# A change to a kernel

A Trainium2 kernel in raw Bass. Each change is traced through the code before it is run; then its result is given, and at the end why.

## The inputs

From the reference program:

~~~python
D_MODEL = 2048
BATCH = 1
SEQ = 512
DEPTH = 1
ATTN_HEADS = 8
ATTN_QK_DIM = 64
ATTN_V_DIM = 2 * ATTN_QK_DIM
ATTN_QK_WIDTH = ATTN_HEADS * 2 * ATTN_QK_DIM
ATTN_WIDTH = ATTN_HEADS * ATTN_V_DIM
Q_BLOCK = 128
MLSTM_HEADS = 4
MLSTM_QK_DIM = 128
MLSTM_V_DIM = 256
MLSTM_QK_WIDTH = MLSTM_HEADS * MLSTM_QK_DIM
MLSTM_WIDTH = MLSTM_HEADS * MLSTM_V_DIM
CONV_WIDTH = 4
CHUNK = 64
N_MEM = 256
CROSS_HEADS = 4
CROSS_HEAD_DIM = 128
CROSS_WIDTH = CROSS_HEADS * CROSS_HEAD_DIM
D_FF = 4 * D_MODEL
EPS = 1e-6
IN_WIDTHS = (ATTN_QK_WIDTH, ATTN_QK_WIDTH, ATTN_WIDTH, 2 * MLSTM_QK_WIDTH, MLSTM_WIDTH, MLSTM_WIDTH, MLSTM_HEADS, MLSTM_HEADS, D_MODEL, D_MODEL)
IN_WIDTH = sum(IN_WIDTHS)
kernel_name = "hybrid_diffattn_mlstm_gated_block"
_drawn_inputs = setup_inputs
def setup_inputs(seed: int = 0) -> dict:
    key = jax.random.key(seed)
    ks = iter(jax.random.split(key, 40))
    f32 = jnp.float32
    def normal(shape, scale):
        return jax.random.normal(next(ks), shape, f32) * scale
    def gain(shape):
        return 1.0 + normal(shape, 0.02)
    L = DEPTH
    return {
        "x": normal((BATCH, SEQ, D_MODEL), 1.0),
        "mem": normal((BATCH, N_MEM, D_MODEL), 1.0),
        "norm_mix": gain((L, D_MODEL)),
        "w_in": normal((L, D_MODEL, IN_WIDTH), D_MODEL ** -0.5),
        "b_igate": normal((L, MLSTM_HEADS), 0.1),
        "b_fgate": jnp.broadcast_to(jnp.linspace(3.0, 6.0, MLSTM_HEADS, dtype=f32), (L, MLSTM_HEADS)) + normal((L, MLSTM_HEADS), 0.1),
        "conv_w": normal((L, CONV_WIDTH, 2 * MLSTM_QK_WIDTH), CONV_WIDTH ** -0.5),
        "conv_b": normal((L, 2 * MLSTM_QK_WIDTH), 0.02),
        "lam_q1": normal((L, ATTN_QK_DIM), 0.1),
        "lam_k1": normal((L, ATTN_QK_DIM), 0.1),
        "lam_q2": normal((L, ATTN_QK_DIM), 0.1),
        "lam_k2": normal((L, ATTN_QK_DIM), 0.1),
        "attn_norm": gain((L, ATTN_V_DIM)),
        "mlstm_norm": gain((L, MLSTM_WIDTH)),
        "w_attn_br": normal((L, ATTN_WIDTH, D_MODEL), ATTN_WIDTH ** -0.5),
        "w_mlstm_br": normal((L, MLSTM_WIDTH, D_MODEL), MLSTM_WIDTH ** -0.5),
        "w_out": normal((L, D_MODEL, D_MODEL), D_MODEL ** -0.5),
        "norm_cross": gain((L, D_MODEL)),
        "norm_mem": gain((L, D_MODEL)),
        "w_cq": normal((L, D_MODEL, CROSS_WIDTH), D_MODEL ** -0.5),
        "w_ckv": normal((L, D_MODEL, 2 * CROSS_WIDTH), D_MODEL ** -0.5),
        "w_co": normal((L, CROSS_WIDTH, D_MODEL), CROSS_WIDTH ** -0.5),
        "norm_mlp": gain((L, D_MODEL)),
        "w_up": normal((L, D_MODEL, D_FF), D_MODEL ** -0.5),
        "w_down": normal((L, D_FF, D_MODEL), D_FF ** -0.5),
        "norm_final": gain((D_MODEL,)),
    }
def setup_inputs(seed=0):
    import zlib
    import numpy as np
    out = dict(_drawn_inputs(seed))
    spreads = {}
    factors = {'norm_mix': 3.127,
     'b_igate': 64.0,
     'conv_b': 8.0,
     'lam_k1': 8.0,
     'lam_q2': 8.0,
     'attn_norm': 7.312,
     'mlstm_norm': 8.0,
     'norm_cross': 8.0,
     'norm_mem': 8.0,
     'norm_mlp': 9.848,
     'norm_final': 7.45}
    for name, (base, spread) in spreads.items():
        noise = np.random.default_rng([zlib.crc32(name.encode()), seed]).standard_normal(out[name].shape)
        drawn = base * np.exp(spread * noise) if base else spread * noise
        out[name] = __import__('jax').numpy.asarray(drawn.astype(out[name].dtype))
    for name, factor in factors.items():
        out[name] = (out[name] * factor).astype(out[name].dtype)
    return out
~~~

## The kernel

This version passes the check below. Parts that the changes do not touch are left out, as marked.

~~~python
import math
from contextlib import ExitStack
import numpy as np
import concourse.bass as bass
from concourse import mybir
F32 = mybir.dt.float32
F32R = mybir.dt.float32r
ACT = mybir.ActivationFunctionType
ALU = mybir.AluOpType
AX = mybir.AxisListType.X
P = 128
SEQ = 512
D = 2048
NT = SEQ // P
KD = D // P
MEM = 256
MT = MEM // P
HEADS = 8
QK = 64
MH = 4
MV = 256
CH = 4
CONV = 4
D_FF = 4 * D
EPS = 1e-6
# ... lines 26 to 34 stand in the diff
G_CKV, G_QK, G_V, G_GATE, G_MO, G_MQK, G_MV = 0, 8, 24, 32, 64, 72, 80
# ... lines 36 to 43 stand in the diff
    return 3 * blk - (2 if blk >= 2 else 0)
class Steps:
    def __init__(self, eng, sem):
        self.eng, self.sem, self.n, self.turn = eng, sem, 0, 0
    def __call__(self, ins):
# ... lines 49 to 51 left out
def hybrid_layer(nc, x, mem, norm_mix, w_in, b_igate, b_fgate, conv_w, conv_b, lam_q1, lam_k1, lam_q2, lam_k2,
                 attn_norm, mlstm_norm, w_attn_br, w_mlstm_br, w_out, norm_cross, norm_mem, w_cq, w_ckv, w_co,
                 norm_mlp, w_up, w_down, norm_final, out):
    ds = bass.ds
    KB = 1024
    NG = NT * MH
    def at(name, offset, shape, dt=F32):
        return nc.alloc_sbuf_tensor_at(name, shape, dt, offset=int(offset))
# ... lines 60 to 74 left out
    turn_mark = const("turn_mark", [P, 1])
# ... lines 76 to 82 left out
    prob_scale = const("prob_scale", [P, 1])
# ... lines 84 to 91 left out
    x_sums = const("x_sums", [P, NT, 4])
    c_sum, c_var, c_rs, c_scale, c_neg, m_sum, m_var, m_inv, f_sum, f_var, f_rs = (
# ... lines 94 to 97 left out
    RAW = cursor[0]
    V_MIX, V_MEM, V_CROSS, V_MLP, V_TAP, V_CB, V_ATT, V_ML, N_VEC = 0, 16, 32, 48, 64, 96, 104, 105, 113
    raw = [at(f"raw{s}", RAW + s * 8 * KB, [P, GR, BLK]) for s in range(4)]
    whi = [at(f"whi{s}", RAW + (32 + 8 * s) * KB, [P, GR, BLK], F32R) for s in range(2)]
    wlo = [at(f"wlo{s}", RAW + (48 + 8 * s) * KB, [P, GR, BLK], F32R) for s in range(2)]
    A = RAW + 64 * KB
    act_hi = at("act_hi", A, [P, KD, SEQ], F32R)
    act_lo = at("act_lo", A + 32 * KB, [P, KD, SEQ], F32R)
    x_junk = [at(f"x_junk{t}", A + t * 8 * KB, [P, D]) for t in range(NT)]
    mem_junk = [at(f"mem_junk{t}", A + (32 + t * 8) * KB, [P, D]) for t in range(MT)]
    vec_rows = at("vec_rows", A + 48 * KB, [P, P])
    hmT = at("hmT", A, [P, KD // 2, SEQ])
    moT = at("moT", A + 16 * KB, [P, KD // 2, SEQ])
    y1T = at("y1T", A + 32 * KB, [P, KD, SEQ])
    R = A + 64 * KB
    memT_hi = at("memT_hi", R, [P, KD, MEM], F32R)
# ... lines 114 to 121 stand in the diff
    R2 = R + 32 * KB
    xs = at("xs", R2, [P, NT, D])
# ... lines 124 to 137 left out
    S = R2 + 32 * KB + 256
    mem_sb = at("mem_sb", S + 4 * KB, [P, MT, D])
    junk = at("junk", S, [P, SEQ])
# ... lines 141 to 155 left out
    state = at("state", M0 + 3648, [P, MH, MV + 1])
    ysum = [at(f"ysum{b}", M0 + 2 * b * KB, [P, SEQ]) for b in range(2)]
# ... lines 158 to 168 stand in the diff
    gates_dram = nc.dram_tensor("gates_scratch", [10, P, 4 * SEQ], F32).ap()
    sem = nc.alloc_semaphore
    vec_loaded, lam_loaded, if_loaded, fin_loaded = (
        sem(n) for n in ("vec_loaded", "lam_loaded", "if_loaded", "fin_loaded"))
    mo_loaded = [sem(f"mo_loaded{a}") for a in range(2)]
    x_again = [sem(f"x_again{j}") for j in range(4)]
    x_loaded = [sem(f"x_loaded{t}") for t in range(NT)]
    m_loaded = [sem(f"m_loaded{t}") for t in range(MT)]
    raw_loaded = [sem(f"raw_loaded{s}") for s in range(4)]
    gate_loaded = [sem(f"gate_loaded{b}") for b in range(2)]
    gate_stored, out_stored = sem("gate_stored"), sem("out_stored")
    hi_ready, lo_ready, granule_used, bank_full = (sem(n) for n in ("hi_ready", "lo_ready", "granule_used", "bank_full"))
    bank_free = [sem(f"bank_free{m}") for m in range(4)]
    dve_step, act_step, pool_step = sem("dve_step"), sem("act_step"), sem("pool_step")
    pool_const, vec_full, vec_ready, mem_ss, mem_rs, rs_diag_ok, rs_row_full, rs_row_ok, memT_full, memT_hi_ok, memT_lo_ok = (
        sem(n) for n in ("pool_const", "vec_full", "vec_ready", "mem_ss", "mem_rs", "rs_diag_ok", "rs_row_full",
                         "rs_row_ok", "memT_full", "memT_hi_ok", "memT_lo_ok"))
    x_ss, x_rs, x_scaled, xT_full, xT_hi_ok, xT_lo_ok = (
        sem(n) for n in ("x_ss", "x_rs", "x_scaled", "xT_full", "xT_hi_ok", "xT_lo_ok"))
    lam_dots, lam_exp, lam_val, lam_full, neg_lam_ok = (
        sem(n) for n in ("lam_dots", "lam_exp", "lam_val", "lam_full", "neg_lam_ok"))
    qk_hi_ok, qk_ready, scores_full, max_ready, probs_ready, mix_ready, mixT_full, mixT_ready = (
        sem(n) for n in ("qk_hi_ok", "qk_ready", "scores_full", "max_ready", "probs_ready", "mix_ready", "mixT_full", "mixT_ready"))
    att_full, att_ms, att_rs, att_scaled, attT_full, att_hi, att_lo = (
        sem(n) for n in ("att_full", "att_ms", "att_rs", "att_scaled", "attT_full", "att_hi", "att_lo"))
    wif_hi_ok, wif_lo_ok, if_full, ifT_ready, if_cols_full, abs_ready, soft_ready, logf_ready, cum_full, u_ready, uT_full, cm_ready, cm_full = (
        sem(n) for n in ("wif_hi_ok", "wif_lo_ok", "if_full", "ifT_ready", "if_cols_full", "abs_ready", "soft_ready", "logf_ready", "cum_full",
                         "u_ready", "uT_full", "cm_ready", "cm_full"))
    pack_ready, weight_ready, conv_first, silu_exp, mqk_ready, vaug_ones = (
        sem(n) for n in ("pack_ready", "weight_ready", "conv_first", "silu_exp", "mqk_ready", "vaug_ones"))
    diag_ready, dqk_full, masked_ready, e_ready, w_ready, n_full, c_full, c_ready = (
        sem(n) for n in ("diag_ready", "dqk_full", "masked_ready", "e_ready", "w_ready", "n_full", "c_full", "c_ready"))
    inter_ready, den_ready, h_sq, h_rs_ok, h_ready, hT_full, hm_ready, hm_hi, hm_lo = (
        sem(n) for n in ("inter_ready", "den_ready", "h_sq", "h_rs_ok", "h_ready", "hT_full", "hm_ready", "hm_hi", "hm_lo"))
    ys_ready, y_hi, y_lo, x1_sq, c_stat, c_rs_ok, x1T_full, x1T_hi, x1T_lo = (
        sem(n) for n in ("ys_ready", "y_hi", "y_lo", "x1_sq", "c_stat", "c_rs_ok", "x1T_full", "x1T_hi", "x1T_lo"))
# ... lines 205 to 213 stand in the diff
        else:
            eng.wait_ge(granule_used, turn * per + (n_last + 1))
    def freed(blk, m, turn=0):
# ... lines 217 to 222 stand in the diff
    def rows(w):
        return w[0].rearrange("(k p) n -> p k n", p=P)
    w_in_v, w_abr_v, w_mbr_v, w_out_v = rows(w_in), rows(w_attn_br), rows(w_mlstm_br), rows(w_out)
    w_cq_v, w_ckv_v, w_co_v, w_up_v, w_down_v = rows(w_cq), rows(w_ckv), rows(w_co), rows(w_up), rows(w_down)
    def cols(k, n=P):
        return slice(k * n, (k + 1) * n)
# ... lines 229 to 231 left out
    def _(sp):
        def load(n, slot, src, turn=0, per=0):
            if n >= 4:
                sp.wait_ge(lo_ready, turn * per + (n - 3))
            sp.dma_start(raw[slot][:], src).then_inc(raw_loaded[slot], 16)
        for t in range(MT):
            sp.dma_start(mem_sb[:, t, :], mem_v[:, t, :]).then_inc(m_loaded[t], 16)
        for first, count, src in ((V_MIX, 16, norm_mix), (V_MEM, 16, norm_mem), (V_CROSS, 16, norm_cross),
                                  (V_MLP, 16, norm_mlp), (V_CB, 8, conv_b), (V_ATT, 1, attn_norm), (V_ML, 8, mlstm_norm)):
# ... lines 241 to 296 left out
        for g in range(2, 4):
            load(G_OUT + g, g, w_out_v[:, GR * g:GR * g + GR, 0:BLK])
            residual(g)
        wide_blocks(w_out_v, G_OUT, 0, 1, 4)
        for g in range(4):
# ... lines 302 to 321 stand in the diff
    def _(pool):
        step = Steps(pool, pool_step)
# ... lines 324 to 350 left out
        def inv_rms_loop(turns, sums, eps, var, out_ap, ready, done):
            base = step.n
            with pool.Fori(0, turns) as i:
                step.turn = i
                pool.wait_ge(ready, i + 1)
                step(nc.gpsimd.tensor_tensor(var[:], sums[:], eps[:], ALU.add))
                nc.gpsimd.tensor_tensor(out_ap[:], var[:], half_neg[:, 0:1], ALU.pow).then_inc(done, 1)
            step.turn, step.n = 0, base + turns
        inv_rms_loop(HEADS * NT, o_ms, eps_att, o_var, o_rs, att_ms, att_rs)
# ... lines 360 to 367 stand in the diff
        step = Steps(act, act_step)
        def split(n, turn=0, per=0):
            act.wait_ge(raw_loaded[n % 4], turn * (per * 4) + (n // 4 + 1) * 16)
            if n >= 2:
                act.wait_ge(granule_used, turn * per + (n - 1))
            nc.scalar.activation(whi[n % 2][:], raw[n % 4][:], ACT.Copy).then_inc(hi_ready, 1)
        def evac(blk, m, n_last, dst, src, turn=0, last_bank=3):
# ... lines 375 to 414 left out
        def score_operands_hi(h, first=False):
# ... lines 416 to 430 left out
        score_operands_hi(0, first=True)
# ... lines 432 to 441 left out
        def attention_head(h, first=False, last=False):
# ... lines 443 to 467 left out
        attention_head(0, first=True)
# ... lines 469 to 550 left out
        def squares(blk, m, j, done, before, turn=0):
            act.wait_ge(bank_free[m], freed(blk, m, turn))
            if before is not None:
                act.wait_ge(done, before)
            nc.scalar.activation(junk[:], xs[:, m, cols(j, BLK)], ACT.Square, accum_out=x_sums[:, m, j:j + 1]).then_inc(done, 1)
# ... lines 556 to 574 left out
        def cross_exponentials(h):
# ... lines 576 to 578 left out
            for t in range(NT):
                nc.scalar.activation(cprob[h % 2][:, t, :], score_bank(h, t // 2)[:, cols(t % 2, MEM)], ACT.Exp,
                                     bias=c_nm[:, h % 2, t:t + 1], scale=c_scale[:, t:t + 1],
                                     accum_out=c_den[:, h % 2, t:t + 1]).then_inc(cexp_ready, 1)
        cross_exponentials(0)
        evac(B_CQ, 3, G_CQ + 3, cqT[:, 3, :], acc[3][:])
        for h in range(CH):
# ... lines 586 to 589 left out
            if h + 2 < CH:
                cross_exponentials(h + 2)
            act.wait_ge(co_full, h + 1)
# ... lines 593 to 634 stand in the diff
        def split(n, turn=0, per=0):
            dve.wait_ge(hi_ready, turn * per + (n + 1))
            nc.vector.tensor_tensor(wlo[n % 2][:], raw[n % 4][:], whi[n % 2][:].bitcast(F32), ALU.subtract).then_inc(lo_ready, 1)
        def transposed_lo(k, hi_ok, bank, dst, hi, gain, done):
# ... lines 639 to 716 left out
        def attention_head(h, last=False):
# ... lines 718 to 749 left out
        step.n = base + HEADS * steps_per_head
# ... lines 751 to 990 left out
        for h in range(CH):
# ... lines 992 to 997 left out
            if h + 1 < CH:
                cross_normalize(h + 1)
# ... lines 1000 to 1007 stand in the diff
                wait_bank(dve, B_CO + j, m, G_CO + j)
                nc.vector.tensor_tensor(xs[:, m, cols(j, BLK)], acc[m][:], xs[:, m, cols(j, BLK)], ALU.add).then_inc(bank_free[m], 1)
        def mlp_scale():
            dve.wait_ge(x2_sq, 16)
# ... lines 1012 to 1075 stand in the diff
                    tile_input=None):
            hooks = hooks or {}
            for g in range(granules):
                for piece in hooks.get((g, 0), ()):
                    piece()
# ... lines 1081 to 1084 left out
                slot = (n + g) % 2
                for m in range(banks):
                    if g == 0 and blk + m > 0 and uses_before(blk, m) > 0:
                        pe.wait_ge(bank_free[m], turn * blk_per + uses_before(blk, m))
                    for k in range(GR):
# ... lines 1090 to 1092 left out
                        first, last = g == 0 and k == 0, g == granules - 1 and k == GR - 1
# ... lines 1094 to 1103 left out
        def features(a_hi, a_lo):
            return lambda m, k, s, i: (whi[s][:, i, cols(m)], wlo[s][:, i, cols(m)], a_hi[:, k, :], a_lo[:, k, :])
        def tokens(a_hi, a_lo):
            return lambda m, k, s, i: (a_hi[:, k, cols(m)], a_lo[:, k, cols(m)], whi[s][:, i, :], wlo[s][:, i, :])
# ... lines 1108 to 1117 left out
            def piece():
                if k == 3:
                    pe.wait_ge(vec_ready, 1)
                if k >= 4:
                    pe.wait_ge(memT_hi_ok, k - 3)
                    pe.wait_ge(memT_lo_ok, k - 3)
                transposes(mem_sb, MT, k, memT_full)
# ... lines 1125 to 1136 left out
        hooks = {(k // 4 - 2, k % 4 + 1): [memory_tile(k)] for k in range(8, KD)}
        hooks[2, 1] = [memory_scales]
        product(B_CKV, G_CKV, 4, features(memT_hi, memT_lo), width=MEM, inputs=memory_input, hooks=hooks)
        def mixer_input(k):
            def piece():
                pe.wait_ge(x_scaled, NT)
                if k == 0:
                    pe.wait_ge(rs_row_ok, 1)
                if k >= 4:
                    pe.wait_ge(xT_hi_ok, k - 3)
                    pe.wait_ge(xT_lo_ok, k - 3)
                transposes(xs, NT, k, xT_full)
# ... lines 1149 to 1174 left out
                def piece():
                    pe.wait_ge(mix_ready, h * NT + (g + 1))
                    for t in range(g + 1):
                        ins = nc.tensor.transpose(aux[2][:, cols(t)], wmix[:, cols(t)], ident[:])
                    ins.then_inc(mixT_full, 1)
                return piece
            def values(g):
                def piece():
                    pe.wait_ge(mixT_ready, h * NT + (g + 1))
                    for t in range(g + 1):
                        ins = nc.tensor.matmul(aux[3][:, 0:P], wmixT[:, cols(t)], av[:, t, ds(h * P, P)],
                                               start=t == 0, stop=t == g)
                    ins.then_inc(att_full, 1)
                return piece
            def output_transpose(g):
                def piece():
                    pe.wait_ge(att_scaled, h * NT + (g + 1))
                    nc.tensor.transpose(aux[3][:, P:2 * P], o_sb[:], ident[:]).then_inc(attT_full, 1)
# ... lines 1193 to 1234 left out
            def piece():
                pe.wait_ge(diag_ready, u + 1)
                if u >= 2:
                    pe.wait_ge(hm_ready, 2 * (u - 1))
                q, k = mqkT[:, h, cols(c)], mqkT[:, MH + h, cols(c)]
                nc.tensor.matmul(aux[0][:, 0:P], ones[:], diag[:], start=True, stop=True)
                nc.tensor.matmul(aux[0][:, P:2 * P], k, q, start=True, stop=True)
                nc.tensor.transpose(aux[0][:, 2 * P:3 * P], k, ident[:]).then_inc(dqk_full, 1)
# ... lines 1243 to 1261 left out
            def piece():
                pe.wait_ge(h_ready, u + 1)
                pe.wait_ge(w_ready, min(u + 2, NG))
                nc.tensor.transpose(aux[0][:, 3 * P:4 * P], num[:, 0:P], ident[:])
                nc.tensor.transpose(aux[3][:, 3 * P:4 * P], num[:, P:2 * P], ident[:]).then_inc(hT_full, 1)
# ... lines 1267 to 1278 left out
        def waits(hi, lo, turn=0, per=0):
            def inputs(g):
                pe.wait_ge(hi, turn * per + GR * (g + 1))
                pe.wait_ge(lo, turn * per + GR * (g + 1))
            return inputs
# ... lines 1284 to 1289 left out
            def piece():
                for m in range(4):
                    pe.wait_ge(bank_free[m], freed(blk + k // 4, m))
                if k >= 4:
                    pe.wait_ge(hi, k - 3)
                    pe.wait_ge(lo, k - 3)
                transposes(xs, NT, k, full)
# ... lines 1297 to 1314 left out
        hooks = {(k // 4 - 2, k % 4 + 1): [x1_tile(k)] for k in range(8, KD)}
        hooks[3, 2] = [lambda: cross_scores(0)]
        hooks[3, 4] = [lambda: cross_scores(1)]
        product(B_CQ, G_CQ, 4, features(act_hi, act_lo), inputs=waits(x1T_hi, x1T_lo), hooks=hooks)
        for h in range(CH):
            for half in range(MT):
                pe.wait_ge(cprob_ready, NT * (h + 1))
                for t in range(NT):
                    ins = nc.tensor.transpose(aux[2 + half][:, cols(t)], cprob[h % 2][:, t, cols(half)], ident[:])
# ... lines 1324 to 1332 left out
        def x2_tile(k):
            return residual_transposes(k, B_CO, x2T_full, x2T_hi, x2T_lo)
        def x2_tiles(j):
            return {(0, 2): [x2_tile(4 * j)], (0, 3): [x2_tile(4 * j + 1)], (0, 4): [x2_tile(4 * j + 2), x2_tile(4 * j + 3)]}
        def head_output(m, h):
            if m == 0:
                pe.wait_ge(co_lo, h + 1)
        pe.wait_ge(cexp_ready, NT * CH)
# ... lines 1341 to 1356 stand in the diff
        "norm_mlp", "w_up", "w_down", "norm_final"]
def kernel(**inputs):
# ... lines 1359 to 1370 left out
~~~

## The check

Each version is built for the chip and then run in the instruction-level simulator with its race detector on. The run must end, and the outputs must be finite and agree with the reference within bounds. A version can fail by a data race, a semaphore race, a deadlock, NaN or inf, wrong values, a read of memory that it has not written, or a refusal by the build. The simulator fills memory that was never written with NaN and refuses most reads of bytes that still belong to an earlier tile. The race detector takes semaphore waits and drains, with what follows from them, as order. Queue order serves between TensorE's matmuls and transposes, except in the row-tile case below; on another engine it does not order a compute instruction's write after an earlier compute instruction's read, whatever the distance. It also counts as data races, when nothing orders them, two engines on one PSUM bank and 32-partition quadrant, reads included; two matmuls from different row tiles of one tiling mode into one bank and quadrant; and two Pool instructions in which different Q7 cores both read or both write the same 16 partitions, the cores being counted from each operand's start partition. A wait on an engine's compute instruction covers its earlier compute instructions. Most reads of SBUF or PSUM bytes last written under another tensor's name are refused, padding included.

## Change 1, to the kernel above

~~~diff
--- before.py
+++ after.py
@@ -26,9 +26,9 @@
 LAM_INIT = 0.8 - 0.6 * math.exp(-0.3 * 0)
 BLK = 512
 GR = 4
-FF_CHUNK = 1024
-FF_TILES = FF_CHUNK // P
-N_FF = D_FF // FF_CHUNK
+FF_CHUNK = 512
+FF_ROUNDS = 7
+BR_TILES = 8
 MASKED = -1.0e30
 C_Q, C_V, C_MQK, C_MV, C_MO = 0, 2048, 3072, 4096, 5120
 C_IF, C_GATES = 6144, 6152
@@ -36,8 +36,17 @@
 G_ABR, G_MBR, G_OUT, G_CQ, G_CO, G_FF = 88, 96, 104, 120, 124, 128
 B_CKV, B_QK, B_V, B_GATE, B_MO, B_MQK, B_MV = 0, 2, 6, 8, 16, 18, 20
 B_ABR, B_MBR, B_OUT, B_CQ, B_CO, B_FF = 22, 26, 30, 34, 35, 39
-FF_GR = 2 * 4 + 4 * 2
-FF_BLK = 6
+PRODUCTS = ("P1", "P2", "P6", "P7", "P5", "P4", "P3")
+WITH_UP = ("P1", "U", "P2", "P6", "U", "P7", "P5", "U", "P4", "P3", "U")
+LAND = {"P1": (0, 0), "P2": (0, 0), "P6": (1, 0), "P7": (1, 1), "P5": (1, 1), "P4": (1, 0), "P3": (0, 1)}
+FRESH = ("P1", "P2", "P7")
+RING = 4
+U_FIRST = 12
+PER_ROUND = 44
+def set_first(s, last=False):
+    return U_FIRST + (11 * s if not last or s < 2 else 11 + 7 * (s - 1))
+def set_units(s, last=False):
+    return PRODUCTS if last and s else WITH_UP
 def uses_before(blk, m):
     return blk - (1 if m >= 2 and blk >= 2 else 0)
 def fulls_before(blk):
@@ -114,8 +123,8 @@
     memT_lo = at("memT_lo", R + 16 * KB, [P, KD, MEM], F32R)
     akT = at("akT", R, [P, HEADS, SEQ])
     av = at("av", R + 16 * KB, [P, NT, HEADS * P])
-    br_hi = at("br_hi", R, [P, FF_TILES, SEQ], F32R)
-    br_lo = at("br_lo", R + 16 * KB, [P, FF_TILES, SEQ], F32R)
+    br_hi = at("br_hi", R, [P, BR_TILES, SEQ], F32R)
+    br_lo = at("br_lo", R + 16 * KB, [P, BR_TILES, SEQ], F32R)
     coT_hi = at("coT_hi", R, [P, CH, SEQ], F32R)
     coT_lo = at("coT_lo", R + 8 * KB, [P, CH, SEQ], F32R)
     cprob = [at(f"cprob{b}", R + (16 + 4 * b) * KB, [P, NT, MEM]) for b in range(2)]
@@ -158,11 +167,18 @@
     cqT = at("cqT", S + 2 * KB, [P, CH, SEQ])
     probT = [at("probT0", S + 10 * KB, [P, SEQ]), at("probT1", R + 24 * KB, [P, SEQ])]
     relu_t = [at(f"relu_t{b}", S + (2 + 2 * b) * KB, [P, SEQ]) for b in range(2)]
-    sq_t = [at(f"sq_t{b}", S + (6 + 2 * b) * KB, [P, SEQ]) for b in range(2)]
+    fhi = [at(f"fhi{s}", RAW + (32 + 4 * s) * KB, [P, 2, BLK], F32R) for s in range(RING)]
+    flo = [at(f"flo{s}", RAW + (48 + 4 * s) * KB, [P, 2, BLK], F32R) for s in range(RING)]
+    wide = [at(f"wide{s}", RAW + s * 8 * KB, [P, 2, 2 * BLK]) for s in range(4)]
+    sides = {n: (at(f"{n}_hi", R + 4 * i * KB, [P, 2, 2 * P], F32R), at(f"{n}_lo", R + (4 * i + 2) * KB, [P, 2, 2 * P], F32R))
+             for i, n in enumerate(PRODUCTS)}
+    t2 = at("t2", R + 28 * KB, [P, 2, BLK])
+    s1, s2 = (at(f"s{i + 1}", S + (6 + 2 * i) * KB, [P, 2, 2 * P]) for i in range(2))
+    hid = at("hid", S + 14 * KB, [P, 4, SEQ])
     CK = S + 14 * KB
     ckT = at("ckT", CK, [P, CH, MEM])
     cv = at("cv", CK + 4 * KB, [P, MT, CH * P])
-    gain_f = at("gain_f", S + 10 * KB, [P, D])
+    gain_f = at("gain_f", A, [P, D])
     assert 3648 + MH * (MV + 1) * 4 <= 9 * KB
     acc = [nc.alloc_psum_tensor(f"acc{m}", [P, BLK], F32) for m in range(4)]
     aux = [nc.alloc_psum_tensor(f"aux{m}", [P, BLK], F32) for m in range(4)]
@@ -205,9 +221,11 @@
     cs_full, cmax_ready, cexp_ready, cprob_ready, cT_full, cT_act, cT_dve, co_full, co_hi, co_lo = (
         sem(n) for n in ("cs_full", "cmax_ready", "cexp_ready", "cprob_ready", "cT_full", "cT_act", "cT_dve",
                          "co_full", "co_hi", "co_lo"))
-    x2_sq, x2T_full, x2T_hi, x2T_lo, relu_ready, hid_hi, hid_lo, x3_sq, f_stat, f_rs_ok, out_ready = (
-        sem(n) for n in ("x2_sq", "x2T_full", "x2T_hi", "x2T_lo", "relu_ready", "hid_hi", "hid_lo", "x3_sq",
-                         "f_stat", "f_rs_ok", "out_ready"))
+    x2_sq, x2T_full, x2T_hi, x2T_lo, x3_sq, f_stat, f_rs_ok, out_ready = (
+        sem(n) for n in ("x2_sq", "x2T_full", "x2T_hi", "x2T_lo", "x3_sq", "f_stat", "f_rs_ok", "out_ready"))
+    unit_hi, unit_lo, unit_used, up_full, up_read, hid_ready, sum_ready, side_hi, side_lo, mix_w_ready, pair_free = (
+        sem(n) for n in ("unit_hi", "unit_lo", "unit_used", "up_full", "up_read", "hid_ready", "sum_ready", "side_hi",
+                         "side_lo", "mix_w_ready", "pair_free"))
     def wait_bank(eng, blk, m, n_last, turn=0, per=4, last_bank=3):
         if m < last_bank:
             eng.wait_ge(bank_full, turn * 3 + (fulls_before(blk) + m + 1))
@@ -217,6 +235,19 @@
         return turn + (uses_before(blk, m) + 1)
     def score_bank(h, half):
         return (acc if h % 2 else aux)[half]
+    def bank_pair(s, name):
+        return (aux[0:2], aux[2:4])[(7 * s + PRODUCTS.index(name)) % 2]
+    def side(name):
+        t, k = {"P1": (0, 0), "P2": (0, 1), "P7": (1, 0), "P4": (1, 1)}[name]
+        return hid[:, 2 * k:2 * k + 2, 2 * t * P:2 * (t + 1) * P]
+    def quarter(s, name):
+        slot, c = {"P1": (2, 0), "P5": (2, 0), "P7": (2, 1), "P2": (3, 0), "P4": (3, 0), "P3": (3, 1)}[name]
+        return wide[slot][:, :, cols(c, BLK)]
+    def four_back(s, pos, last=False):
+        units = set_units(s, last)
+        if pos >= 4:
+            return s, units[pos - 4]
+        return s - 1, set_units(s - 1, last)[pos - 4] if s else WITH_UP[pos - 4]
     x_v = x[0].rearrange("(t p) d -> p t d", p=P)
     mem_v = mem[0].rearrange("(t p) d -> p t d", p=P)
     out_v = out[0].rearrange("(t p) d -> p t d", p=P)
@@ -302,20 +333,45 @@
             load(G_CQ + g, g, w_cq_v[:, GR * g:GR * g + GR, :])
         for j in range(4):
             load(G_CO + j, j, w_co_v[:, :, cols(j, BLK)])
-        sp.wait_ge(co_lo, CH)
+        def load_up(slot, c, part, g):
+            q = 2 * part + g
+            sp.dma_start(raw[slot][:], w_up_v[:, GR * q:GR * q + GR, ds(c * FF_CHUNK, BLK)]).then_inc(raw_loaded[slot], 16)
+        def load_down(slot, c, k, s):
+            sp.dma_start(wide[slot][:], w_down_v[:, ds(c * 4 + 2 * k, 2), cols(s % 2, 2 * BLK)]).then_inc(raw_loaded[slot], 16)
+        for slot in range(2):
+            sp.wait_ge(lo_ready, G_FF - 3 + slot)
+            load_up(slot, 0, 0, slot)
+        for slot in range(2):
+            sp.wait_ge(lo_ready, G_FF - 1 + slot)
+            load_up(2 + slot, 0, 1, slot)
+        for slot in range(2):
+            sp.wait_ge(unit_lo, 2 * slot + 2)
+            load_up(slot, 1, 0, slot)
+        def down_round(t, last=False):
+            for s in range(4):
+                at_ = set_first(s - 1, last) if s else set_first(0) - 11
+                n = len(set_units(s - 1, last)) if s else 11
+                with_up = not last or s == 0
+                c, half = 2 * t + s // 2, s + 3
+                sp.wait_ge(unit_lo, t * PER_ROUND + (at_ + (7 if n == 11 else 5)))
+                load_down(2, c, 0, s)
+                if with_up:
+                    sp.wait_ge(unit_lo, t * PER_ROUND + (at_ + n - 2))
+                    load_up(0, 2 * t + half // 2, half % 2, 0)
+                sp.wait_ge(unit_lo, t * PER_ROUND + (at_ + n - (1 if n == 11 else 0)))
+                load_down(3, c, 1, s)
+                if with_up:
+                    sp.wait_ge(unit_lo, t * PER_ROUND + (at_ + n))
+                    load_up(1, 2 * t + half // 2, half % 2, 1)
+        down_round(0)
+        with sp.Fori(1, FF_ROUNDS) as t:
+            down_round(t)
+        down_round(FF_ROUNDS, last=True)
+        sp.wait_ge(unit_used, FF_ROUNDS * PER_ROUND + set_first(1))
         sp.dma_start(gain_f[:], norm_final.partition_broadcast(P)).then_inc(fin_loaded, 16)
-        with sp.Fori(0, N_FF) as i:
-            for j in range(2):
-                for g in range(4):
-                    load(G_FF + 4 * j + g, g, w_up_v[:, GR * g:GR * g + GR, ds(i * FF_CHUNK + BLK * j, BLK)],
-                         turn=i, per=FF_GR)
-            for j in range(4):
-                for g in range(2):
-                    load(G_FF + 8 + 2 * j + g, (2 * j + g) % 4,
-                         w_down_v[:, ds(i * FF_TILES + GR * g, GR), cols(j, BLK)], turn=i, per=FF_GR)
-        for t in range(NT):
+        for i, t in enumerate((2, 3, 0, 1)):
             for half in range(2):
-                sp.wait_ge(out_ready, 2 * t + half + 1)
+                sp.wait_ge(out_ready, 2 * i + half + 1)
                 sp.dma_start(out_v[:, t, cols(half, D // 2)], xs[:, t, cols(half, D // 2)]).then_inc(out_stored, 16)
         sp.wait_ge(out_stored, 2 * NT * 16)
     @block.gpsimd
@@ -360,8 +416,8 @@
         inv_rms_loop(NG, h_ms, eps_ml, h_var, h_rs, h_sq, h_rs_ok)
         pool.wait_ge(c_stat, 1)
         inv_rms(c_rs[:], c_var[:], c_sum[:], D, c_rs_ok)
-        for t in range(NT):
-            pool.wait_ge(f_stat, t + 1)
+        for i, t in enumerate((2, 3, 0, 1)):
+            pool.wait_ge(f_stat, i + 1)
             inv_rms(f_rs[:, t:t + 1], f_var[:, t:t + 1], f_sum[:, t:t + 1], D, f_rs_ok)
     @block.scalar
     def _(act):
@@ -593,42 +649,100 @@
             nc.scalar.activation(coT_hi[:, h, :], acc[2 + h % 2][:], ACT.Copy).then_inc(co_hi, 1)
         def mlp_input_hi(k):
             transposed_hi(k, x2T_full, aux[k % 4][:], act_hi[:, k, :], V_MLP, x2T_hi)
+        def unit_split_hi(n, src, t=0):
+            if n >= RING or not isinstance(t, int) or t:
+                act.wait_ge(unit_used, t * PER_ROUND + (n - RING + 1))
+            nc.scalar.activation(fhi[n % RING][:], src, ACT.Copy).then_inc(unit_hi, 1)
+        def up_hi(n, slot, loads, t=0):
+            act.wait_ge(raw_loaded[slot], t * 64 + (512 + 16 * loads))
+            unit_split_hi(n, raw[slot][:, 2 * (n % 2):2 * (n % 2) + 2, :], t)
         for j in range(4):
-            split(G_CO + j + 1)
+            if j < 3:
+                split(G_CO + j + 1)
+            else:
+                act.wait_ge(granule_used, G_FF - 1)
+                up_hi(0, 0, 1)
+                up_hi(1, 0, 1)
             for m in range(4):
                 if j:
                     mlp_input_hi(4 * (j - 1) + m)
                 if m:
                     squares(B_CO + j, m - 1, j, x2_sq, 4 * j + m - 1 or None)
             squares(B_CO + j, 3, j, x2_sq, 4 * j + 3)
-        def hidden_hi(i, k):
-            act.wait_ge(bank_free[k % 4], freed(B_FF + k // 4, k % 4, i * FF_BLK))
-            nc.scalar.activation(br_hi[:, k, :], sq_t[k % 2][:], ACT.Copy).then_inc(hid_hi, 1)
-        def ff_chunk(i, first=False, last=False):
-            for j in range(2):
-                for g in range(4):
-                    split(G_FF + 4 * j + g + 1, i, FF_GR)
-                    if first and (j, g) == (0, 0):
-                        for k in range(12, KD):
-                            mlp_input_hi(k)
-                for k in range(4 * j, 4 * j + 4):
-                    wait_bank(act, B_FF + j, k % 4, G_FF + 4 * j + 3, i * FF_BLK) if k % 4 < 3 else \
-                        act.wait_ge(granule_used, i * FF_GR + (G_FF + 4 * j + 4))
-                    nc.scalar.activation(relu_t[k % 2][:], acc[k % 4][:], ACT.Relu).then_inc(relu_ready, 1)
-                    if k % 4:
-                        hidden_hi(i, k - 1)
-                hidden_hi(i, 4 * j + 3)
-            for j in range(4):
-                for g in range(2):
-                    if not (last and (j, g) == (3, 1)):
-                        split(G_FF + 8 + 2 * j + g + 1, i, FF_GR)
-                for m in range(4):
-                    k = 4 * j + m
-                    squares(B_FF + 2 + j, m, j, x3_sq, None if first and k == 0 else i * 16 + k, i * FF_BLK)
-        ff_chunk(0, first=True)
-        with act.Fori(1, N_FF - 1) as i:
-            ff_chunk(i)
-        ff_chunk(N_FF - 1, last=True)
+        def hidden(c, n, t=0):
+            if not isinstance(c, int) or c:
+                act.wait_ge(side_lo, c * 7)
+            for m in range(5):
+                if m < 4:
+                    if m < 3:
+                        act.wait_ge(up_full, c * 3 + (m + 1))
+                    else:
+                        act.wait_ge(unit_used, t * PER_ROUND + (n + 1))
+                    if m >= 2 or not isinstance(c, int) or c:
+                        act.wait_ge(hid_ready, c * 4 + max(m - 1, 0))
+                    nc.scalar.activation(relu_t[m % 2][:], acc[m][:], ACT.Relu).then_inc(up_read, 1)
+                if m:
+                    act.wait_ge(up_read, c * 4 + m)
+                    nc.scalar.activation(hid[:, m - 1, :], relu_t[(m - 1) % 2][:], ACT.Square).then_inc(hid_ready, 1)
+        def side_split_hi(name, c):
+            if name == "P1":
+                act.wait_ge(hid_ready, c * 4 + 4)
+            elif name in ("P6", "P7", "P5", "P3"):
+                act.wait_ge(sum_ready, c * 4 + {"P6": 2, "P7": 3, "P5": 1, "P3": 4}[name])
+            src = s2[:] if name == "P6" else s1[:] if name == "P5" else side("P2" if name == "P3" else name)
+            nc.scalar.activation(sides[name][0][:], src, ACT.Copy).then_inc(side_hi, 1)
+        act.wait_ge(granule_used, G_FF)
+        up_hi(2, 1, 1)
+        up_hi(3, 1, 1)
+        for k in range(12, KD):
+            mlp_input_hi(k)
+        for n in range(4, 8):
+            up_hi(n, 2 + (n - 4) // 2, 33 - 32)
+        for n in range(8, 11):
+            up_hi(n, (n - 8) // 2, 2)
+        hidden(0, 7)
+        up_hi(11, 1, 2)
+        for name in PRODUCTS[0:5]:
+            side_split_hi(name, 0)
+        def down_set(t, s, last=False):
+            first, units, c = set_first(s, last), set_units(s, last), 2 * t + s // 2
+            up = 0
+            for pos, name in enumerate(units):
+                n = first + pos
+                if s % 2 and pos == 3:
+                    hidden(c + 1, first - 1, t)
+                if name == "U":
+                    up_hi(n, up // 2, 3 + s, t)
+                    up += 1
+                elif name in ("P1", "P2", "P3"):
+                    act.wait_ge(raw_loaded[2 if name == "P1" else 3], t * 64 + (512 + 16 * (2 + s)))
+                    unit_split_hi(n, quarter(s, name), t)
+                else:
+                    act.wait_ge(mix_w_ready, t * 16 + (4 * s + {"P5": 1, "P6": 2, "P7": 3, "P4": 4}[name]))
+                    unit_split_hi(n, t2[:] if name == "P6" else quarter(s, name), t)
+                of, done = four_back(s, pos, last)
+                if of % 2 and done != "U" and not (last and of == 3):
+                    side_split_hi(done, 2 * t + (of + 1) // 2)
+        def down_round(t, last=False):
+            for s in range(4):
+                down_set(t, s, last)
+        down_round(0)
+        with act.Fori(1, FF_ROUNDS) as t:
+            down_round(t)
+        down_round(FF_ROUNDS, last=True)
+        def final_squares(m, j, n):
+            if n:
+                act.wait_ge(x3_sq, n)
+            nc.scalar.activation(junk[:], xs[:, m, cols(j, BLK)], ACT.Square, accum_out=x_sums[:, m, j:j + 1]).then_inc(x3_sq, 1)
+        landed = 2 + 28 * FF_ROUNDS
+        act.wait_ge(pair_free, landed + 21)
+        for n in range(8):
+            final_squares(n // 2, n % 2, n)
+        for products, pieces in ((2, ((0, 2), (1, 2))), (6, ((2, 2), (2, 3), (3, 2), (3, 3))), (7, ((0, 3), (1, 3)))):
+            act.wait_ge(pair_free, landed + 21 + products)
+            for m, j in pieces:
+                n += 1
+                final_squares(m, j, n)
     @block.vector
     def _(dve):
         step = Steps(dve, dve_step)
@@ -1000,8 +1114,17 @@
         cross_output_lo(CH - 1)
         def mlp_input_lo(k):
             transposed_lo(k, x2T_hi, aux[k % 4][:], act_lo[:, k, :], act_hi[:, k, :], V_MLP, x2T_lo)
+        def unit_split_lo(n, src, t=0):
+            dve.wait_ge(unit_hi, t * PER_ROUND + (n + 1))
+            nc.vector.tensor_tensor(flo[n % RING][:], src, fhi[n % RING][:].bitcast(F32), ALU.subtract).then_inc(unit_lo, 1)
+        def up_lo(n, slot, t=0):
+            unit_split_lo(n, raw[slot][:, 2 * (n % 2):2 * (n % 2) + 2, :], t)
         for j in range(4):
-            split(G_CO + j + 1)
+            if j < 3:
+                split(G_CO + j + 1)
+            else:
+                up_lo(0, 0)
+                up_lo(1, 0)
             for m in range(4):
                 if j:
                     mlp_input_lo(4 * (j - 1) + m)
@@ -1012,64 +1135,153 @@
             step(nc.vector.reduce_sum(m_sum[:], x_sums[:], AX))
             step(nc.vector.tensor_scalar(m_var[:], m_sum[:], 1.0 / D, EPS, ALU.mult, ALU.add))
             step(nc.vector.reciprocal(m_inv[:], m_var[:]))
-        def hidden_lo(i, k):
-            dve.wait_ge(hid_hi, i * FF_TILES + (k + 1))
-            nc.vector.tensor_tensor(br_lo[:, k, :], sq_t[k % 2][:], br_hi[:, k, :].bitcast(F32), ALU.subtract).then_inc(hid_lo, 1)
-        def ff_chunk(i, first=False, last=False):
-            for j in range(2):
-                for g in range(4):
-                    split(G_FF + 4 * j + g + 1, i, FF_GR)
-                    if first and (j, g) == (0, 0):
-                        for k in range(12, KD):
-                            mlp_input_lo(k)
-                        mlp_scale()
-                for k in range(4 * j, 4 * j + 4):
-                    if k >= 2:
-                        dve.wait_ge(hid_lo, i * FF_TILES + (k - 1))
-                    dve.wait_ge(relu_ready, i * FF_TILES + (k + 1))
-                    nc.vector.tensor_tensor(sq_t[k % 2][:], relu_t[k % 2][:], acc[k % 4][:], ALU.mult).then_inc(bank_free[k % 4], 1)
-                    if k % 4:
-                        hidden_lo(i, k - 1)
-                hidden_lo(i, 4 * j + 3)
-            for j in range(4):
-                for g in range(2):
-                    if not (last and (j, g) == (3, 1)):
-                        split(G_FF + 8 + 2 * j + g + 1, i, FF_GR)
-                for m in range(4):
-                    if m < 3:
-                        wait_bank(dve, B_FF + 2 + j, m, 0, i * FF_BLK)
-                    else:
-                        dve.wait_ge(granule_used, i * FF_GR + (G_FF + 8 + 2 * j + 2))
-                    nc.vector.scalar_tensor_tensor(out=xs[:, m, cols(j, BLK)], in0=acc[m][:], scalar=m_inv[:, m:m + 1],
-                                                   in1=xs[:, m, cols(j, BLK)], op0=ALU.mult, op1=ALU.add).then_inc(bank_free[m], 1)
-                    if last and j == 3:
-                        if m:
-                            final_scale(m - 1)
-                        final_sum(m)
-                if last and j == 0:
-                    dve.wait_ge(fin_loaded, 16)
-                if last and j < 3:
-                    for m in range(4):
-                        final_gain(m, j)
-        def final_gain(m, j):
-            dve.wait_ge(x3_sq, (N_FF - 1) * 16 + 4 * j + m + 1)
-            ins = nc.vector.tensor_tensor(xs[:, m, cols(j, BLK)], xs[:, m, cols(j, BLK)], gain_f[:, cols(j, BLK)], ALU.mult)
-            if j == 3:
-                step(ins)
-        def final_sum(m):
-            dve.wait_ge(x3_sq, (N_FF - 1) * 16 + 12 + m + 1)
+        def side_sum(name, c):
+            n = c * 4 + {"S1": 0, "S2": 1, "S3": 2, "S4": 3}[name]
+            if name == "S1":
+                dve.wait_ge(hid_ready, c * 4 + 4)
+                if not isinstance(c, int) or c:
+                    dve.wait_ge(side_lo, c * 7)
+                ins = nc.vector.tensor_tensor(s1[:], side("P7"), side("P4"), ALU.add)
+            else:
+                dve.wait_ge(sum_ready, n)
+                if name == "S2":
+                    ins = nc.vector.tensor_tensor(s2[:], s1[:], side("P1"), ALU.subtract)
+                elif name == "S3":
+                    ins = nc.vector.tensor_tensor(side("P7"), side("P1"), side("P7"), ALU.subtract)
+                else:
+                    dve.wait_ge(side_lo, c * 7 + 2)
+                    ins = nc.vector.tensor_tensor(side("P2"), side("P2"), s2[:], ALU.subtract)
+            ins.then_inc(sum_ready, 1)
+        def side_split_lo(name, c):
+            dve.wait_ge(side_hi, c * 7 + (PRODUCTS.index(name) + 1))
+            src = s2[:] if name == "P6" else s1[:] if name == "P5" else side("P2" if name == "P3" else name)
+            nc.vector.tensor_tensor(sides[name][1][:], src, sides[name][0][:].bitcast(F32), ALU.subtract).then_inc(side_lo, 1)
+        def mixed_weights(name, s, t, first, units):
+            n = 4 * s + {"T1": 0, "T2": 1, "T3": 2, "T4": 3}[name]
+            if name == "T1":
+                dve.wait_ge(unit_lo, t * PER_ROUND + (first + 1))
+                ins = nc.vector.tensor_tensor(quarter(s, "P5"), quarter(s, "P7"), quarter(s, "P1"), ALU.subtract)
+            elif name == "T2":
+                dve.wait_ge(raw_loaded[3], t * 64 + (512 + 16 * (2 + s)))
+                dve.wait_ge(mix_w_ready, t * 16 + n)
+                ins = nc.vector.tensor_tensor(t2[:], quarter(s, "P3"), quarter(s, "P5"), ALU.subtract)
+            elif name == "T3":
+                ins = nc.vector.tensor_tensor(quarter(s, "P7"), quarter(s, "P3"), quarter(s, "P7"), ALU.subtract)
+            else:
+                dve.wait_ge(unit_lo, t * PER_ROUND + (first + units.index("P2") + 1))
+                dve.wait_ge(mix_w_ready, t * 16 + n)
+                ins = nc.vector.tensor_tensor(quarter(s, "P4"), quarter(s, "P2"), t2[:], ALU.subtract)
+            ins.then_inc(mix_w_ready, 1)
+        def land(name, n, s, t):
+            half, side_ = LAND[name]
+            k = 7 * s + PRODUCTS.index(name)
+            dve.wait_ge(unit_used, t * PER_ROUND + (n + 1))
+            dve.wait_ge(pair_free, t * 28 + (k + 2))
+            for i, bank in enumerate(bank_pair(s, name)):
+                m, j = 2 * half + i, 2 * (s % 2) + side_
+                ins = nc.vector.scalar_tensor_tensor(out=xs[:, m, cols(j, BLK)], in0=bank[:], scalar=m_inv[:, m:m + 1],
+                                                     in1=xs[:, m, cols(j, BLK)], op0=ALU.mult, op1=ALU.add)
+            ins.then_inc(pair_free, 1)
+        up_lo(2, 1)
+        up_lo(3, 1)
+        for k in range(12, KD):
+            mlp_input_lo(k)
+        mlp_scale()
+        nc.vector.memset(turn_mark[:], 0.0).then_inc(pair_free, 1)
+        nc.vector.memset(prob_scale[:], 0.0).then_inc(pair_free, 1)
+        for n in range(4, 8):
+            up_lo(n, 2 + (n - 4) // 2)
+        for n in range(8, 12):
+            up_lo(n, (n - 8) // 2)
+        side_sum("S1", 0)
+        side_split_lo("P1", 0)
+        side_sum("S2", 0)
+        side_sum("S3", 0)
+        side_split_lo("P2", 0)
+        side_sum("S4", 0)
+        side_split_lo("P6", 0)
+        side_split_lo("P7", 0)
+        def down_set(t, s, first_round=False, last=False):
+            first, units, c = set_first(s, last), set_units(s, last), 2 * t + s // 2
+            n_next = len(units)
+            up = 0
+            for pos, name in enumerate(units):
+                n = first + pos
+                of, done = four_back(s, pos, last)
+                if done != "U" and not (first_round and of < 0):
+                    land(done, n - 4, of, t)
+                if pos == 1:
+                    mixed_weights("T1", s, t, first, units)
+                if pos == 2:
+                    mixed_weights("T2", s, t, first, units)
+                if pos == 3:
+                    mixed_weights("T3", s, t, first, units)
+                if pos == 4:
+                    mixed_weights("T4", s, t, first, units)
+                if name == "U":
+                    up_lo(n, up // 2, t)
+                    up += 1
+                else:
+                    unit_split_lo(n, t2[:] if name == "P6" else quarter(s, name), t)
+                if s % 2 == 0 and not (last and s):
+                    if pos == 0:
+                        side_split_lo("P5", c)
+                    if pos == 2:
+                        side_split_lo("P4", c)
+                    if pos == 3:
+                        side_split_lo("P3", c)
+                if s % 2 and not last:
+                    if pos == 5:
+                        side_split_lo("P1", c + 1)
+                        side_sum("S1", c + 1)
+                        side_sum("S2", c + 1)
+                    if pos == 6:
+                        side_sum("S3", c + 1)
+                    if pos == 7:
+                        side_split_lo("P2", c + 1)
+                    if pos == 8:
+                        side_sum("S4", c + 1)
+                        side_split_lo("P6", c + 1)
+                    if pos == 10:
+                        side_split_lo("P7", c + 1)
+                if last and s == 1:
+                    if pos == 5:
+                        side_sum("S1", c + 1)
+                        side_split_lo("P1", c + 1)
+                        side_sum("S2", c + 1)
+                    if pos == 6:
+                        side_sum("S3", c + 1)
+                        side_split_lo("P2", c + 1)
+                if last and s == 2:
+                    if pos == 0:
+                        side_sum("S4", c)
+                        side_split_lo("P6", c)
+                    if pos in (1, 2, 3, 4):
+                        side_split_lo(PRODUCTS[pos + 2], c)
+        def down_round(t, first_round=False, last=False):
+            for s in range(4):
+                down_set(t, s, first_round, last)
+        down_round(0, first_round=True)
+        with dve.Fori(1, FF_ROUNDS) as t:
+            down_round(t)
+        down_round(FF_ROUNDS, last=True)
+        def final_gain(m, half):
+            part = xs[:, m, cols(half, D // 2)]
+            return nc.vector.tensor_tensor(part, part, gain_f[:, cols(half, D // 2)], ALU.mult)
+        dve.wait_ge(fin_loaded, 16)
+        dve.wait_ge(x3_sq, 8)
+        for m, name in enumerate(("P7", "P5", "P4", "P3")):
+            land(name, set_first(3, True) + 3 + m, 3, FF_ROUNDS)
+            final_gain(m, 0)
+        for i, (m, n) in enumerate(((2, 12), (3, 14), (0, 15), (1, 16))):
+            dve.wait_ge(x3_sq, n)
             nc.vector.reduce_sum(f_sum[:, m:m + 1], x_sums[:, m, :], AX).then_inc(f_stat, 1)
-            final_gain(m, 3)
-        def final_scale(m):
-            dve.wait_ge(f_rs_ok, m + 1)
+            step(final_gain(m, 1))
+        for i, m in enumerate((2, 3, 0, 1)):
+            dve.wait_ge(f_rs_ok, i + 1)
             for half in range(2):
                 piece = xs[:, m, cols(half, D // 2)]
                 nc.vector.tensor_scalar(piece, piece, f_rs[:, m:m + 1], None, ALU.mult).then_inc(out_ready, 1)
-        ff_chunk(0, first=True)
-        with dve.Fori(1, N_FF - 1) as i:
-            ff_chunk(i)
-        ff_chunk(N_FF - 1, last=True)
-        final_scale(NT - 1)
     @block.tensor
     def _(pe):
         def product(blk, n, granules, operands, turn=0, blk_per=1, n_per=0, banks=4, width=BLK, hooks=None, inputs=None,
@@ -1341,16 +1553,62 @@
         for j in range(4):
             hooks = x2_tiles(j - 1) if j else {}
             product(B_CO + j, G_CO + j, 1, tokens(coT_hi, coT_lo), hooks=hooks, tile_input=None if j else head_output)
-        def ff_chunk(i, first=False):
-            for j in range(2):
-                product(B_FF + j, G_FF + 4 * j, 4, features(act_hi, act_lo), turn=i, blk_per=FF_BLK, n_per=FF_GR,
-                        inputs=waits(x2T_hi, x2T_lo), hooks=x2_tiles(3) if first and j == 0 else {})
-            for j in range(4):
-                product(B_FF + 2 + j, G_FF + 8 + 2 * j, 2, tokens(br_hi, br_lo), turn=i, blk_per=FF_BLK, n_per=FF_GR,
-                        inputs=waits(hid_hi, hid_lo, i, FF_TILES))
-        ff_chunk(0, first=True)
-        with pe.Fori(1, N_FF) as i:
-            ff_chunk(i)
+        def up_unit(n, u, c, t=0, hooks=None):
+            pe.wait_ge(unit_lo, t * PER_ROUND + (n + 1))
+            s = n % RING
+            for m in range(4):
+                if u == 0:
+                    if isinstance(c, int) and c == 0:
+                        pe.wait_ge(bank_free[m], freed(B_CO + 3, m))
+                    else:
+                        pe.wait_ge(up_read, c * 4 + (m - 3))
+                for i in range(2):
+                    k = 2 * u + i
+                    if isinstance(c, int) and c == 0 and m == 0:
+                        pe.wait_ge(x2T_lo, k + 1)
+                    nc.tensor.matmul(acc[m][:], fhi[s][:, i, cols(m)], act_hi[:, k, :], start=k == 0, stop=False)
+                    nc.tensor.matmul(acc[m][:], fhi[s][:, i, cols(m)], act_lo[:, k, :], start=False, stop=False)
+                    ins = nc.tensor.matmul(acc[m][:], flo[s][:, i, cols(m)], act_hi[:, k, :], start=False, stop=k == KD - 1)
+                if m == 3:
+                    ins.then_inc(unit_used, 1)
+                elif u == 7:
+                    ins.then_inc(up_full, 1)
+                for piece in (hooks or {}).get(m, ()):
+                    piece()
+        def down_unit(name, n, s, c, t):
+            pe.wait_ge(unit_lo, t * PER_ROUND + (n + 1))
+            if s % 2 == 0:
+                pe.wait_ge(side_lo, c * 7 + (PRODUCTS.index(name) + 1))
+            pe.wait_ge(pair_free, t * 28 + (7 * s + PRODUCTS.index(name) + 1))
+            a_hi, a_lo = sides[name]
+            r = n % RING
+            for m, bank in enumerate(bank_pair(s, name)):
+                for i in range(2):
+                    nc.tensor.matmul(bank[:], a_hi[:, i, cols(m)], fhi[r][:, i, :], start=i == 0 and name in FRESH, stop=False,
+                                     skip_group_check=True)
+                    nc.tensor.matmul(bank[:], a_hi[:, i, cols(m)], flo[r][:, i, :], start=False, stop=False,
+                                     skip_group_check=True)
+                    ins = nc.tensor.matmul(bank[:], a_lo[:, i, cols(m)], fhi[r][:, i, :], start=False, stop=i == 1,
+                                           skip_group_check=True)
+            ins.then_inc(unit_used, 1)
+        def down_round(t, last=False):
+            for s in range(4):
+                first, c, half, up = set_first(s, last), 2 * t + s // 2, s + 3, 0
+                for pos, name in enumerate(set_units(s, last)):
+                    if name == "U":
+                        up_unit(first + pos, 4 * (half % 2) + up, 2 * t + half // 2, t)
+                        up += 1
+                    else:
+                        down_unit(name, first + pos, s, c, t)
+        up_unit(0, 0, 0, hooks={1: [x2_tile(12)], 2: [x2_tile(13)], 3: [x2_tile(14), x2_tile(15)]})
+        for u in range(1, 8):
+            up_unit(u, u, 0)
+        for u in range(4):
+            up_unit(8 + u, u, 1)
+        down_round(0)
+        with pe.Fori(1, FF_ROUNDS) as t:
+            down_round(t)
+        down_round(FF_ROUNDS, last=True)
     ctx.close()
 _INS = ["x", "mem", "norm_mix", "w_in", "b_igate", "b_fgate", "conv_w", "conv_b", "lam_q1", "lam_k1", "lam_q2", "lam_k2",
         "attn_norm", "mlstm_norm", "w_attn_br", "w_mlstm_br", "w_out", "norm_cross", "norm_mem", "w_cq", "w_ckv", "w_co",
~~~

### Trace

**Step 1. Hunks in order.**
- Constants: 512-wide chunks, `FF_ROUNDS` 7, unit lists `PRODUCTS` and `WITH_UP`, `LAND`, `FRESH`, `RING` 4, `U_FIRST` 12, `PER_ROUND` 44.
- SBUF: `fhi`/`flo` over `whi`/`wlo`, `wide` over `raw`, `sides` and `t2` at R, `s1`/`s2` and `hid` at S, `gain_f` moved to A.
- Semaphores: `unit_hi`, `unit_lo`, `unit_used`, `up_full`, `up_read`, `hid_ready`, `sum_ready`, `side_hi`, `side_lo`, `mix_w_ready`, `pair_free`.
- Helpers: `bank_pair` over aux, `side`, `quarter`, `four_back`.
- SP: new up and down loads, gain load, output order 2,3,0,1.
- Pool: `f_stat` order.
- ACT: `up_hi`, `hidden`, `side_split_hi`, `down_set`, final squares.
- DVE: low parts, sums, mixed weights, `land`, final phase.
- PE: `up_unit` on acc, `down_unit` on aux pairs.

**Step 2. Is the algebra right?** With A11=`side("P1")`, A12=P2, A21=P7, A22=P4: S1=A21+A22, S2=S1-A11, S3=A11-A21 stored over A21, S4=A12-S2. Weights: T1=B12-B11, T2=B22-T1, T3=B22-B12, and T4 is stored as B21-T2. Pairs alternate, so pair 0 of set 0 holds P1, P1+P6, +P5, +P3; pair 1 holds P2, then fresh P7, then P7+P4. Landing gives (0,0)=P1+P2, (1,0)=(P1+P6)+(P7+P4), (1,1)=P7+(P1+P6+P5), (0,1)=P1+P6+P5+P3. These are the Winograd sums with the P4 sign folded into the weight. `start` is set on i==0 of P1, P2, P7 only, each writing a whole bank on all partitions. The Trainium skill's PSUM page says the non-fresh ones then accumulate where the bits are set, and DVE reads leave those bits alone. Values agree.

**Step 3. Space.** `sides` take 7*4 = 28 KiB from R, `t2` the last 4 KiB, ending at R2. `hid` spans S+14 to S+22 KiB, as `ckT` and `cv` did. `s1`/`s2` lie in S+6 to S+10. Nothing grows.

**Step 4. Handover of raw and split buffers.** Granules end at 127 (G_CO+3). Slot 0 is reloaded after `lo_ready` 125, covering granule 124; slots 1, 2, 3 after 126, 127, 128. Each slot has 32 former loads, 512, so the first up load is 528, as `512 + 16 * loads` has with loads=1. `fhi[0:2]` cover whi0, last used by granule 126: `act.wait_ge(granule_used, G_FF - 1)` is 127. Units 2 and 3 wait for 128. No overlap remains.

**Step 5. Down loads.** t=0, s=0: at_=1, n=11. Slot 2 waits for `unit_lo` 8, after units 4 and 5 that read it; slot 3 for 11; slot 0 for 10, after units 8 and 9; slot 1 for 12. Next set: at_=12, slot 2 waits for 19, and P7 and P5 are units 17 and 18. Slot 3 waits for 22, P3 being unit 21. Counts on slots 2 and 3 are 2+s, on 0 and 1 they are 3+s, four per round, which is 64. These match the waits. In the last round the firsts are 12, 23, 30, 37, and n=7 gives 5 and 7, covering P5 and P3.

**Step 6. Aux banks.** Two memsets give `pair_free` 2. Product k waits for k+1, meaning landing k-2 is complete, the previous user of that pair. `land` waits for `unit_used` n+1 and for k+2, the previous landing. DVE thus never touches a pair PE is writing. The x2 transposes in aux are read by ACT before DVE's low parts, and DVE's memsets follow those, so unit P1 is ordered after them.

**Step 7. Acc banks.** For chunk c, `pe.wait_ge(up_read, c * 4 + (m - 3))` is the read of bank m of chunk c-1. `up_full` rises on m=0,1,2 at u==7, three per chunk; m=3 reports through `unit_used`. Which chunks exist? Before the rounds: chunk 0 in full and four units of chunk 1. In a round, s=0 finishes chunk 2t+1, s=1 and s=2 do chunk 2t+2, s=3 half of 2t+3. Round 7 has U units only in s=0, finishing chunk 15. Sixteen chunks give `up_full` a final value of 48.

**Step 8. Who consumes the chunks?** ACT calls `hidden(0, 7)` and then, in `down_set`, `if s % 2 and pos == 3: hidden(c + 1, first - 1, t)`.
- Round 0, s=1: c=0, hidden(1, 22), and unit 22 is the last up unit of chunk 1. Right.
- Round 0, s=3: c=1, hidden(2, 44), last up unit of set 2. Right.
- Middle round t=3: s=1 calls hidden(7), s=3 calls hidden(8). Both exist.
- Last round t=7, s=1: c=14, hidden(15, 22, 7). `up_full` is asked for 46, 47, 48. Met.
- Last round, s=3: c = 14 + 1 = 15. `PRODUCTS` has position 3 (P7), so hidden(16, 36, 7) is issued. Does a guard on `last` stop it? The side split below has `not (last and of == 3)`, but the hidden call has only `s % 2 and pos == 3`.

**Step 9. What does hidden(16) wait for?** First `side_lo` 112: sixteen chunks of seven splits, reached by DVE in set 2 of the last round. Then m=0: `act.wait_ge(up_full, c * 3 + (m + 1))` = 49. The total from step 7 is 48 and no other line increments `up_full`. The wait can never be met.

**Step 10. What stops behind it?** ACT has issued `unit_hi` for units 37, 38, 39 of round 7 and never reaches unit 40. DVE waits in `unit_split_lo` for that `unit_hi`, PE waits for `unit_lo`, and no final square, `f_stat` or `out_ready` follows; SP waits on `out_ready` for ever.

**Step 11. Anything earlier?** DVE's side work for the last round: s=1 pos 5 and 6 give P1, S1, S2, S3, P2; s=2 gives S4, P6, then P7, P5, P4, P3 at pos 1 to 4, while ACT's matching high parts come from `four_back` at s=1 pos 4 to 6 and s=2 pos 0 to 3. Orders match. Mixed weights: T1 overwrites the P1 quarter after its own `unit_lo` wait; T2 waits for T1, so T3's overwrite of the quarter T1 read is ordered; T4 waits for P2's `unit_lo`. `gain_f` over `act_hi` waits for `unit_used` 7*44+23 = 331, past the last up unit. `turn_mark` and `prob_scale` are memset anew; their other users lie in lines left out, so a conflict there cannot be settled from the print.

**Step 12. Weighing.** The algebra, ring, banks and loads hold on the printed lines. One fault is certain on every schedule: ACT asks for `up_full` 49 when only 48 increments exist. The forecast is a hang in set 3 of the last round.

Verdict before the run: it deadlocks (chance of passing: 4 in 100).

### Result

The version deadlocked.

~~~text
DeadlockException: Deadlock detected!
simulate(): machine quiescent with 38 timeline(s) still parked — deadlock:
  core 0 I-1001: parked on SemWait { wait: SyncWait { sync_type: semaphore, id: 232, ant_name: Some("f_stat"), wait_mode: sem_ge_imm, wait_value: Some(1), wait_reg: None }, receive_overhead_ns: 35 }
  core 0 I-12828: parked on SemWait { wait: SyncWait { sync_type: semaphore, id: 245, ant_name: Some("pair_free"), wait_mode: sem_ge_imm, wait_value: Some(220), wait_reg: None }, receive_overhead_ns: 29 }
[cut]
~~~

## Trying a fix

Steps 8 and 9 name the fault: ACT's hidden(16) wants `up_full` 49 of 48. `f_stat` 1 is Pool's wait. `pair_free` 220 = 196 + 24 is PE's before set 3's P6: DVE lands P1 at position 4, but position 3 lacks ACT's `unit_hi`. The call needs a guard.

~~~diff
--- before.py
+++ after.py
@@ -710,5 +710,5 @@
             for pos, name in enumerate(units):
                 n = first + pos
-                if s % 2 and pos == 3:
+                if s % 2 and pos == 3 and not (last and s == 3):
                     hidden(c + 1, first - 1, t)
                 if name == "U":
~~~

Chunk 15 stays the last one evacuated, so ACT goes on to units 40 to 43 and the final squares. `pair_free` then reaches 226, which the last wait, 198 + 28, asks for, and `x3_sq` reaches 16. No counter that remains needed counts from chunk 16. The risk is a race or a wrong value that the hang hid, in the final phase or against left-out users of `turn_mark` and `prob_scale`. Chance of passing: 83 in 100.

The patched version gave wrong values.

~~~text
output 0 (1, 512, 2048): relative error 9.874e-01 (under 2e-2 is asked for); farthest at (0, 162, 331): -11.487614631652832 for 25.133228302001953
~~~

### A second try, on top of the first

The first try's cause is gone: the run ends. Its hang hid wrong values. `up_hi` and `up_lo` pick the half of `raw[slot]` by `n % 2`, while PE multiplies by `act_hi[:, k, :]` with `k = 2 * u + i`, and `u` follows `up`. In `WITH_UP` the U units stand at 1, 4, 7 and 10. Sets 0 and 2 start at 12 and 34, so their units are 13, 16, 19, 22 and 35, 38, 41, 44: parities 1, 0, 1, 0 where `up` has 0, 1, 0, 1. Each pair of weight halves meets the wrong rows of the activations. Sets 1 and 3 start at 23 and 45 and come out right, as do units 0 to 11. The half must follow `up`, on ACT and DVE alike; `n` must keep the ring slot and the counts.

~~~diff
--- before.py
+++ after.py
@@ -654,7 +654,8 @@
                 act.wait_ge(unit_used, t * PER_ROUND + (n - RING + 1))
             nc.scalar.activation(fhi[n % RING][:], src, ACT.Copy).then_inc(unit_hi, 1)
-        def up_hi(n, slot, loads, t=0):
+        def up_hi(n, slot, loads, t=0, up=None):
+            part = (n if up is None else up) % 2
             act.wait_ge(raw_loaded[slot], t * 64 + (512 + 16 * loads))
-            unit_split_hi(n, raw[slot][:, 2 * (n % 2):2 * (n % 2) + 2, :], t)
+            unit_split_hi(n, raw[slot][:, 2 * part:2 * part + 2, :], t)
         for j in range(4):
             if j < 3:
@@ -713,5 +714,5 @@
                     hidden(c + 1, first - 1, t)
                 if name == "U":
-                    up_hi(n, up // 2, 3 + s, t)
+                    up_hi(n, up // 2, 3 + s, t, up)
                     up += 1
                 elif name in ("P1", "P2", "P3"):
@@ -1118,6 +1119,7 @@
             dve.wait_ge(unit_hi, t * PER_ROUND + (n + 1))
             nc.vector.tensor_tensor(flo[n % RING][:], src, fhi[n % RING][:].bitcast(F32), ALU.subtract).then_inc(unit_lo, 1)
-        def up_lo(n, slot, t=0):
-            unit_split_lo(n, raw[slot][:, 2 * (n % 2):2 * (n % 2) + 2, :], t)
+        def up_lo(n, slot, t=0, up=None):
+            part = (n if up is None else up) % 2
+            unit_split_lo(n, raw[slot][:, 2 * part:2 * part + 2, :], t)
         for j in range(4):
             if j < 3:
@@ -1220,5 +1222,5 @@
                     mixed_weights("T4", s, t, first, units)
                 if name == "U":
-                    up_lo(n, up // 2, t)
+                    up_lo(n, up // 2, t, up)
                     up += 1
                 else:
~~~

Unit u then takes weight rows 2u and 2u + 1 in every set, the rows PE pairs with them. No wait, count or space changes, and a slot is reloaded only after both of its halves are split, so no new race should arise. The landings and the final order, recounted, agree with the sums. What remains is a second wrong value under this one, perhaps in left-out lines, or the error of the longer sums; both look small. Chance of passing: 90 in 100.

The patched version passed the check.

The run confirms the second fault; the patched version was not run on a chip. The patch cures it: each half of `raw[slot]` now follows `up` on both engines, with no wait added and nothing of the change given up. The guard was needed too: its own run ended, with wrong values. The calls without `up` keep `n % 2`, which is right for units 0 to 11 because they are consecutive and start at 0.

## Why change 1 failed

The hang's rule comes from the code: a wait above the total of increments never ends. The Trainium skill's page on debugging hangs lists unsatisfiable semaphore waits as a cause, so a chip would hang too. Before the change each chunk was evacuated inside its own `ff_chunk`, and the look-ahead `split` at the end of a chunk had a guard on `last`.

The second rule also comes from the code: both factors of a contraction must name the same rows. `up_hi` and `up_lo` agreed with each other, so the high and low parts came from the same wrong rows, and every count stayed right. No wait or race check can see that; only the comparison with the reference does. Before the change a split took a whole granule, `raw[n % 4][:]`, so there was no half to choose. As the slip lies in the addresses, a chip would compute the wrong values as well.

The trace in hindsight. The forecast was right. Steps 7 to 9 decided it: 48 increments against a wait for 49, at `hidden(16, 36, 7)`.

Step 10 is false in "PE waits for `unit_lo`": PE's P6 is unit 39, whose low part DVE has issued, and PE parks on `pair_free` with 219 reached.

Step 12 is false in "The algebra, ring, banks and loads hold on the printed lines". The second run gave wrong values, from the choice of half by `n % 2`. As the `n` passed counts within a round, set 0 of every round and set 2 of every round but the last, which has no U units there, swap the halves. The patched version takes the half from `up`.

Step 11 left the left-out uses of `turn_mark` and `prob_scale` open. The patched version keeps both memsets and passed, so the check found no conflict there.

To carry over. When a software-pipelined loop is peeled with a `last` flag, check every look-ahead call for the guard and compare its wait with the total of increments. Where units are interleaved, check that a buffer half chosen by `n % 2` still follows the consumer's own index.
